# A change to a kernel

A Trainium2 kernel in Tile for eight cores. Each change is traced through the code before it is run; then its result is given, and at the end why.

## The inputs

From the reference program:

~~~python
D_MODEL = 1024
BATCH = 1
SEQ = 512
DEPTH = 1
CHUNK = 64
D_MIX = D_MODEL
D_LRU = D_MIX // 2
D_SGU = D_MIX - D_LRU
LRU_HEADS = 8
LRU_HEAD_DIM = D_LRU // LRU_HEADS
CONV_WIDTH = 4
LRU_C = 8.0
SGU_HEADS = 8
SGU_HEAD_DIM = D_SGU // SGU_HEADS
SGU_BLOCK = 128
N_GROUPS = 4
EXPERTS_PER_GROUP = 8
N_EXPERTS = N_GROUPS * EXPERTS_PER_GROUP
TOP_K = 2
D_EXPERT = D_MODEL // 2
MOE_BLOCK = 512
EPS = 1e-6
kernel_name = "hybrid_rglru_gmlp_hmoe_block"
_drawn_inputs = setup_float32
def setup_float32(seed: int = 0) -> dict:
    key = jax.random.key(0)
    ks = jax.random.split(key, 32)
    f32 = jnp.float32
    L = DEPTH
    nrm = lambda k, shape, scale: jax.random.normal(k, shape, f32) * scale
    gain = lambda k, shape: 1.0 + 0.01 * jax.random.normal(k, shape, f32)
    base = jax.random.uniform(ks[10], (L, D_LRU), f32, 0.9, 0.999) ** (1.0 / LRU_C)
    lru_lambda = jnp.log(base) - jnp.log1p(-base)
    return {
        "x": nrm(ks[0], (BATCH, SEQ, D_MODEL), 1.0),
        "c": nrm(ks[1], (BATCH, D_MODEL), 1.0),
        "ada_w": nrm(ks[2], (L, D_MODEL, 6 * D_MODEL), D_MODEL ** -0.5),
        "ada_b": nrm(ks[3], (L, 6 * D_MODEL), 0.01),
        "norm1_g": gain(ks[4], (L, D_MODEL)),
        "w_in": nrm(ks[5], (L, D_MODEL, 2 * D_MIX), D_MODEL ** -0.5),
        "conv_w": nrm(ks[6], (L, CONV_WIDTH, D_LRU), CONV_WIDTH ** -0.5),
        "conv_b": nrm(ks[7], (L, D_LRU), 0.01),
        "gate_a_w": nrm(ks[8], (L, LRU_HEADS, LRU_HEAD_DIM, LRU_HEAD_DIM), LRU_HEAD_DIM ** -0.5),
        "gate_a_b": nrm(ks[9], (L, D_LRU), 0.01),
        "gate_i_w": nrm(ks[11], (L, LRU_HEADS, LRU_HEAD_DIM, LRU_HEAD_DIM), LRU_HEAD_DIM ** -0.5),
        "gate_i_b": nrm(ks[12], (L, D_LRU), 0.01),
        "lru_lambda": lru_lambda,
        "sgu_ln_g": gain(ks[13], (L, D_SGU)),
        "sgu_ln_b": nrm(ks[14], (L, D_SGU), 0.01),
        "sgu_w": nrm(ks[15], (L, SGU_HEADS, SGU_BLOCK, SGU_BLOCK), SGU_BLOCK ** -0.5),
        "sgu_b": gain(ks[16], (L, SGU_HEADS, SGU_BLOCK)),
        "w_out": nrm(ks[17], (L, D_MIX, D_MODEL), D_MIX ** -0.5),
        "norm2_g": gain(ks[18], (L, D_MODEL)),
        "router_group_w": nrm(ks[19], (L, D_MODEL, N_GROUPS), D_MODEL ** -0.5),
        "router_group_b": nrm(ks[20], (L, N_GROUPS), 0.01),
        "router_expert_w": nrm(ks[21], (L, D_MODEL, N_EXPERTS), D_MODEL ** -0.5),
        "router_expert_b": nrm(ks[22], (L, N_EXPERTS), 0.01),
        "expert_w1": nrm(ks[23], (L, N_EXPERTS, D_MODEL, D_EXPERT), D_MODEL ** -0.5),
        "expert_w3": nrm(ks[24], (L, N_EXPERTS, D_MODEL, D_EXPERT), D_MODEL ** -0.5),
        "expert_w2": nrm(ks[25], (L, N_EXPERTS, D_EXPERT, D_MODEL), D_EXPERT ** -0.5),
        "final_g": gain(ks[26], (D_MODEL,)),
    }
def setup_float32(seed=0):
    import zlib
    import numpy as np
    out = dict(_drawn_inputs(seed))
    spreads = {}
    factors = {'norm1_g': 12.86,
     'conv_b': 28.624,
     'gate_a_b': 64.0,
     'gate_i_b': 195.792,
     'sgu_ln_g': 200.0,
     'sgu_ln_b': 200.0,
     'sgu_b': 64.0,
     'norm2_g': 35.219,
     'router_group_b': 29.417,
     'router_expert_b': 118.173,
     'final_g': 164.374}
    for name, (base, spread) in spreads.items():
        noise = np.random.default_rng([zlib.crc32(name.encode()), seed]).standard_normal(out[name].shape)
        drawn = base * np.exp(spread * noise) if base else spread * noise
        out[name] = __import__('jax').numpy.asarray(drawn.astype(out[name].dtype))
    for name, factor in factors.items():
        out[name] = (out[name] * factor).astype(out[name].dtype)
    return out
def setup_inputs():
    return {k: jnp.asarray(v).astype(jnp.bfloat16) for k, v in setup_float32(0).items()}
~~~

## The kernel

This version passes the check below. Parts that the changes do not touch are left out, as marked.

~~~python
import math
import concourse.bass as bass
from concourse import mybir
BF = mybir.dt.bfloat16
F32 = mybir.dt.float32
ACT = mybir.ActivationFunctionType
OP = mybir.AluOpType
AX = mybir.AxisListType
ENG = mybir.EngineType
EPS = 1e-6
CAP = 72
OFF = 128 - CAP
OV = 2 * CAP - 128
def input_shard_spec():
    ax = ("core_a", "core_b", "hbm")
    return {
        "expert_w1": (None, ax, None, None),
        "expert_w3": (None, ax, None, None),
        "expert_w2": (None, ax, None, None),
        "ada_w": (None, ax, None),
        "c": (None, ax),
        "gate_a_w": (None, ax, None, None),
        "gate_i_w": (None, ax, None, None),
        "sgu_w": (None, ax, None, None),
        "sgu_b": (None, ax, None),
        "conv_w": (None, None, ax),
        "conv_b": (None, ax),
        "gate_a_b": (None, ax),
        "gate_i_b": (None, ax),
        "lru_lambda": (None, ax),
        "sgu_ln_g": (None, ax),
        "sgu_ln_b": (None, ax),
    }
def kernel(tc, ins, outs):
    nc = tc.nc
    ins = {k: v[tuple(slice(None) for _ in v.shape)] for k, v in ins.items()}
    V, S, G, T = nc.vector, nc.scalar, nc.gpsimd, nc.tensor
    with tc.sbuf_pool(name="sb", bufs=1) as pool, tc.psum_pool(name="ps", bufs=8) as pp:
        def sb(name, shape, dt=F32, tag=None):
            return pool.tile(shape, dt, name=name, tag=tag or name)
        def bank(name, dt=F32):
            return pp.tile([128, 512 if dt == F32 else 1024], dt, name=name, tag="bank")
        loads = []
        def after(i, j):
            tc.add_manual_dep(i.ins, j.ins.name, mybir.DependencyInfo(mybir.DependencyClass.Sync, mybir.DependencyReason.DATA))
        def ld(out, in_, depth=None, eng=None):
            i = (eng or nc.sync).dma_start(out=out, in_=in_)
            if depth:
                if len(loads) >= depth:
                    after(i, loads[-depth])
                loads.append(i)
            return i
# ... lines 53 to 55 left out
        Yall = sb("Yall", [128, 8, 128], BF)
        h2a = [sb("h2a%d" % h, [128, 4, 512], BF) for h in range(2)]
        Wd = sb("Wd", [128, 4, 4])
        Yr = [sb("Yr%d" % h, [128, 4, 512], BF) for h in range(2)]
        outA_ = sb("outA", [128, 8, 512], BF)
        outA = [outA_[0:64], outA_[64:128]]
        with tc.collective(replica_groups=[list(range(8))],
                           shared_outs=[modA[:], modB[:], statA[:], Yall[:], h2a[0][:], h2a[1][:], Wd[:],
                                        Yr[0][:], Yr[1][:], outA_[:]],
                           sems=12) as cc, \
                tc.manual_schedule(engines={ENG.SP, ENG.PE, ENG.Activation, ENG.DVE, ENG.Pool}):
            def send(i, dst, src, rep=None, rea=None, sizes=None):
                kw = dict(repeat=rep) if rep else dict(rearrange=rea)
                if sizes:
                    kw["sizes"] = sizes
                return cc.remote_dma_broadcast_einops(dst, src, remote_sem=cc.sems[i], **kw)
            def got(i, inc, dst):
                cc.wait_inc(cc.sems[i], inc, acquire=[dst])
            ccol = sb("ccol", [128, 1], BF)
            ld(ccol[:], ins["c"].rearrange("a p -> p a"))
            ada = sb("ada", [128, 6144], BF)
            ld(ada[:, 0:2048], ins["ada_w"][0][:, 0:2048])
            pidS = nc.sync.partition_id()
            xt = sb("xt", [128, 4, 1024], BF)
            xv = ins["x"][0].rearrange("(n p) d -> p n d", p=128)
            ld(xt[:, 0:2], xv[:, 0:2])
            vecs = sb("vecs", [65, 128], BF)
            chv = sb("chv", [8, 64], BF)
# ... lines 84 to 88 left out
            def small():
                def l(out, in_):
                    ld(out, in_, eng=nc.scalar)
                l(vecs[0:48], ins["ada_b"][0].rearrange("(m p) -> m p", p=128))
                l(vecs[48:56], ins["norm1_g"][0].rearrange("(m p) -> m p", p=128))
                l(vecs[56:64], ins["norm2_g"][0].rearrange("(m p) -> m p", p=128))
                l(vecs[64:65], ins["sgu_b"][0])
            def small2():
                def l(out, in_):
                    ld(out, in_, eng=nc.gpsimd)
                l(chv[0:4], ins["conv_w"][0])
                for i, n in enumerate(("conv_b", "gate_a_b", "gate_i_b", "lru_lambda")):
                    l(chv[4 + i:5 + i], ins[n])
                l(gw[:, 0], ins["gate_a_w"][0, 0])
                l(gw[:, 1], ins["gate_i_w"][0, 0])
                l(sguw[:], ins["sgu_w"][0, 0])
                l(lngb[:, 0], ins["sgu_ln_g"].broadcast_to([128, 64]))
                l(lngb[:, 1], ins["sgu_ln_b"].broadcast_to([128, 64]))
                l(wr[:, :, 0:4], ins["router_group_w"][0].rearrange("(k p) g -> p k g", p=128))
                l(wr[:, :, 4:36], ins["router_expert_w"][0].rearrange("(k p) g -> p k g", p=128))
                l(rb[:, 0:4], ins["router_group_b"].broadcast_to([64, 4]))
                l(rb[:, 4:36], ins["router_expert_b"].broadcast_to([64, 32]))
            win = sb("win", [128, 8, 4, 64], BF)
            wv = ins["w_in"][0].rearrange("(k p) (q c) -> p k q c", p=128, q=4)
            lw = [ld(win[:, k], wv[:, k, :, bass.ds(pidS * 64, 64)]) for k in range(8)]
            ld(xt[:, 2:4], xv[:, 2:4])
            D = 4
            for i in range(4):
                ld(ada[:, 2048 + 1024 * i:3072 + 1024 * i], ins["ada_w"][0][:, 2048 + 1024 * i:3072 + 1024 * i], D)
            wout = sb("wout", [128, 8, 1024], BF)
            for rr in range(4):
                for h in range(2):
                    wo = ins["w_out"][0, 512 * h:512 * h + 512].rearrange("(r c) d -> c r d", c=64)
                    ld(wout[64 * h:64 * h + 64, 2 * rr:2 * rr + 2], wo[:, 2 * rr:2 * rr + 2], D)
            w1, w3, w2 = {}, {}, {}
            def loadw(e, tag1, tag3, gate=None):
                for dst, name, tag in ((w1, "w1", tag1), (w3, "w3", tag3)):
                    t = sb("%s_%d" % (name, e), [128, 8, 512], BF, tag=tag)
                    src = ins["expert_" + name][0, e].rearrange("(k p) f -> p k f", p=128)
                    for i in range(4):
                        ld(t[:, 2 * i:2 * i + 2], src[:, 2 * i:2 * i + 2], D)
                    dst[e] = t
            for e in range(3):
                loadw(e, "w1_%d" % e, "w3_%d" % e)
            wz = sb("wz", [128, 512], BF)
            V.memset(wz[:], 0.0)
            pw = bank("warm")
            def warm(n):
                for i in range(n):
                    T.matmul(pw[:], wz[:, 0:128], wz[:], start=True, stop=True)
            warm(8)
            S.preload_act_table_set("natural_log_exp_and_others")
            th = sb("th", [128, 1])
            S.activation(th[:], ccol[:], ACT.Exp, scale=-1.0)
            small()
            idf = sb("idf", [128, 128])
            G.memset(idf[:], 0.0)
            G.affine_select(out=idf[:], in_=idf[:], compare_op=OP.not_equal, fill=1.0, base=0,
                            pattern=[[-1, 128]], channel_multiplier=1)
            mh = sb("mh", [128, 4])
            V.memset(mh[:], -0.5)
            cst = sb("cst", [128, 2])
            V.memset(cst[:, 0:1], EPS)
            V.memset(cst[:, 1:2], 0.25)
            onesb = sb("onesb", [128, 128], BF)
            V.memset(onesb[:], 1.0)
            selw = sb("selw", [128, 112], BF)
            V.memset(selw[:], 0.0)
            psuv = bank("psuv")
            V.memset(psuv[:], 0.0)
            trib = sb("trib", [128, 128], BF)
            G.affine_select(out=trib[:], in_=onesb[:], compare_op=OP.is_gt, fill=0.0, base=0,
                            pattern=[[1, 128]], channel_multiplier=-1)
            iof = sb("iof", [128, 4, CAP], tag="P")
            iot = sb("iot", [128, 4, CAP], BF)
            iov = sb("iov", [128, 4, OV])
            for e in range(2):
                G.iota(iof[:, e::2], pattern=[[0, 2], [1 - 2 * e, CAP]], base=-256 + e * (CAP - 1), channel_multiplier=0, allow_small_or_imprecise_dtypes=True)
                G.iota(iov[:, e::2], pattern=[[0, 2], [1 - 2 * e, OV]], base=CAP - 1 if e else OFF, channel_multiplier=0, allow_small_or_imprecise_dtypes=True)
            G.tensor_copy(iot[:], iof[:])
            idb = sb("idb", [128, 128], BF)
            V.tensor_copy(idb[:], idf[:])
            sel16 = sb("sel16", [128, 16])
            V.tensor_reduce(out=sel16[:], in_=idf[:].rearrange("p (a b) -> p b a", b=16), axis=AX.X, op=OP.add)
            V.tensor_copy(selw[:, 48:64], sel16[:])
            V.tensor_scalar(th[:], th[:], 1.0, None, OP.add)
            V.reciprocal(th[:], th[:])
            cond2 = sb("cond2", [128, 2], BF)
            V.tensor_mul(cond2[:, 0:1], th[:], ccol[:])
            V.scalar_tensor_tensor(cond2[:, 1:2], th[:], ccol[:], cond2[:, 0:1], OP.mult, OP.subtract)
            psmA = bank("psmA")
            for m in range(16):
                im = T.matmul(psmA[:, 2 * m:2 * m + 2], ada[:, 128 * m:128 * m + 128], cond2[:], start=True, stop=True)
                if m == 0:
                    after(lw[2], im)
            partA = sb("partA", [128, 16])
            V.tensor_reduce(out=partA[:], in_=psmA[:, 0:32].rearrange("p (m t) -> p m t", t=2), axis=AX.X, op=OP.add)
            incA = send(0, modA[:], partA[:], rep="R p f -> S p R f")
            small2()
            warm(3)
            xT = sb("xT", [128, 8, 512], BF)
            ssq = sb("ssq", [128, 4])
            rstd = sb("rstd", [128, 4])
            junk = sb("junk", [128, 1024], BF)
            wp2 = sb("wp2", [128, 1024], BF, tag="hs")
            def turnx(nn, k, eng):
                pst = bank("pst", BF)
                for kk in range(2):
                    for n in range(2):
                        T.transpose(pst[:, 256 * kk + 128 * n:256 * kk + 128 * n + 128],
                                    xt[:, 2 * nn + n, 128 * (k + kk):128 * (k + kk) + 128], idb[:])
                eng(xT[:, k:k + 2, 256 * nn:256 * nn + 256], pst[:, 0:512].rearrange("p (a b) -> p a b", a=2))
            def ssqx(nn, n, eng):
                a = ssq[:, 2 * nn + n:2 * nn + n + 1]
                if eng is V:
                    V.scalar_tensor_tensor(wp2[:], xt[:, 2 * nn + n], 1.0, xt[:, 2 * nn + n], OP.mult, OP.mult, accum_out=a)
                else:
                    S.activation(junk[:], xt[:, 2 * nn + n], ACT.Square, accum_out=a)
            def rstdx(nn):
                r = rstd[:, 2 * nn:2 * nn + 2]
                S.activation(r, ssq[:, 2 * nn:2 * nn + 2], ACT.Ln, scale=1.0 / 1024, bias=cst[:, 0:1])
                S.activation(r, r, ACT.Exp, scale=-0.5)
            for k in range(0, 8, 2):
                turnx(0, k, V.tensor_copy if k != 2 else S.copy)
            ssqx(0, 0, S)
            ssqx(0, 1, S)
            psv = bank("psv", BF)
            T.transpose(psv[:, 0:65], vecs[:], idb[0:65, 0:65])
            cv = sb("cv", [128, 65])
            V.tensor_copy(cv[:], psv[:, 0:65])
            warm(4)
            psv2 = bank("psv2", BF)
            ch = sb("ch", [64, 8])
            winf = win[:].rearrange("p k q c -> p k (q c)")
# ... lines 223 to 226 left out
            got(0, incA, modA[:])
            V.tensor_reduce(out=mA[:], in_=modA[:].rearrange("p r f -> p f r"), axis=AX.X, op=OP.add)
            V.tensor_add(mA[:], mA[:], cv[:, 0:16])
            V.scalar_tensor_tensor(sg1[:], mA[:, 8:16], 1.0, cv[:, 48:56], OP.add, OP.mult)
            def hi(k):
                if k < 3:
                    V.tensor_scalar(wp[:, 0, k], winf[:, k], sg1[:, k:k + 1], None, OP.mult)
                else:
                    S.activation(wp[:, 0, k], winf[:, k], ACT.Copy, scale=sg1[:, k:k + 1])
            def lo(k):
                V.scalar_tensor_tensor(wp[:, 1, k], winf[:, k], sg1[:, k:k + 1], wp[:, 0, k], OP.mult, OP.subtract)
            def uvmm(k, ns):
                for n in ns:
                    for hl in range(2):
                        T.matmul(psuv[:, 128 * n:128 * n + 128], xT[:, k, 128 * n:128 * n + 128], wp[:, hl, k, 128:256],
                                 start=False, stop=(k == 7 and hl == 1), skip_group_check=True)
            psz = [bank("psz%d" % hf) for hf in range(2)]
            def zmm(k, hf):
                for hl in range(2):
                    T.matmul(psz[hf][:, 0:256], wp[:, hl, k, 0:128], xT[:, k, 256 * hf:256 * hf + 256],
                             start=(k == 0 and hl == 0), stop=(k == 7 and hl == 1))
            psR = bank("psR")
            Rb = sb("Rb", [128, 512])
            def rmm(hf):
                for n in (2 * hf, 2 * hf + 1):
                    T.matmul(psR[:, 128 * n:128 * n + 128], rstd[:, n:n + 1].broadcast_to([128, 128]), idf[:], start=True, stop=True)
            hi(0)
            hi(1)
# ... lines 255 to 261 left out
            for k in range(8):
# ... lines 263 to 269 left out
                if k == 5:
                    T.transpose(psv2[0:64, 0:8], chv[:], idb[0:8, 0:8])
            S.copy(Rb[:, 0:256], psR[:, 0:256])
            V.tensor_copy(ch[:], psv2[0:64, 0:8])
            nsp = sb("nsp", [64, 1])
# ... lines 275 to 279 left out
            ssqx(1, 1, V)
            psb2 = bank("psb2")
            for o in (0, 2):
                for k in range(8):
                    T.matmul(psb2[:, 128 + o:130 + o], winf[:, k, 64 * o:64 * o + 128], sh1[:, k], start=(k == 0), stop=(k == 7))
            rstdx(1)
            bch = sb("bch", [128, 4])
            V.tensor_reduce(out=bch[:, 0:2], in_=psb2[:, 128:132].rearrange("p (a b) -> p a b", a=2), axis=AX.X, op=OP.add)
            swk = sb("swk", [64, 1])
            V.tensor_reduce(out=swk[:], in_=ch[:, 0:4], axis=AX.X, op=OP.add)
            V.tensor_scalar(bch[:, 2:3], bch[:, 0:1], -1.0, None, OP.mult)
            cbias = sb("cbias", [64, 1])
# ... lines 292 to 301 left out
            xc = sb("xc", [64, 512])
# ... lines 303 to 308 left out
            Y = sb("Y", [128, 8, 128], BF)
            Yv = Y[:].rearrange("p s (h t) -> p s h t", h=2)
            H = [slice(0, 256), slice(256, 512)]
            def conv(hf):
                c, o = H[hf], 256 * hf
                V.tensor_mul(q[:, 3 + o:259 + o], psz[hf][:, 0:256], Rb[:, c])
                if hf == 0:
                    turnx(1, 0, S.copy)
                    turnx(1, 2, S.copy)
                S.activation(xc[:, c], q[0:64, 3 + o:259 + o], ACT.Identity, scale=ch[:, 3:4], bias=cbias[:])
                for k in range(3):
                    V.scalar_tensor_tensor(xc[:, c], q[0:64, o + k:o + k + 256], ch[:, k:k + 1], xc[:, c], OP.mult, OP.add)
            def geluz(hf):
                c, o = H[hf], 256 * hf
                S.activation(gg[:, c], q[64:128, 3 + o:259 + o], ACT.Gelu_apprx_tanh, bias=bch[64:128, 0:1])
            psgt = [None, None]
            def gatemm(hf):
                c = H[hf]
                psgt[hf] = bank("psgate")
                T.matmul(psgt[hf][0:64, 0:256], gw[:, 0], xcb[:, c], start=True, stop=True)
                T.matmul(psgt[hf][0:64, 256:512], gw[:, 1], xcb[:, c], start=True, stop=True)
            def gatetanh(hf):
                c = H[hf]
                S.activation(tr[:, c], psgt[hf][0:64, 0:256], ACT.Tanh, scale=0.5, bias=hb[:, 0:1])
                S.activation(ti[:, c], psgt[hf][0:64, 256:512], ACT.Tanh, scale=0.5, bias=hb[:, 1:2])
# ... lines 334 to 354 left out
            U, W = slice(0, 64), slice(64, 128)
# ... lines 356 to 453 left out
            mB = sb("mB", [128, 32])
# ... lines 455 to 463 left out
            for k in range(8):
                for hl in range(2):
                    T.matmul(psrb[0:64, 0:36], mBh[:, 8 + k, hl:hl + 1].broadcast_to([128, 64]), wr[:, k],
                             start=(k == 0 and hl == 0), stop=(k == 7 and hl == 1))
            rbias = sb("rbias", [64, 36])
            V.tensor_add(rbias[:], psrb[0:64, 0:36], rb[:])
# ... lines 470 to 475 left out
            h2 = [sb("h2_%d" % h, [64, 512], BF) for h in range(2)]
            psx = [bank("psx%d" % pc) for pc in range(4)]
            pslg = bank("pslg")
            psh = bank("psh", BF)
            for pc in range(4):
                for m in (2 * pc, 2 * pc + 1):
                    for r in range(8):
                        for hl in range(2):
                            T.matmul(psx[pc][:, 64 * (m % 2):64 * (m % 2) + 64], wout[:, r, 128 * m:128 * m + 128],
                                     Yall[:, r, 64 * hl:64 * hl + 64], start=(r == 0 and hl == 0), stop=(r == 7 and hl == 1))
            for pc in range(5):
                ms = slice(2 * pc, 2 * pc + 2)
                if pc < 4:
                    for m in (2 * pc, 2 * pc + 1):
                        V.scalar_tensor_tensor(x2T[:, m], psx[pc][:, 64 * (m % 2):64 * (m % 2) + 64], mB[:, m:m + 1], xTo[:, m], OP.mult, OP.add)
                    for m in (2 * pc, 2 * pc + 1):
                        S.activation(tb[:, 0, m], x2T[:, m], ACT.Copy, scale=sg2[:, m:m + 1])
                    S.activation(sq[:, ms], x2T[:, ms], ACT.Square)
                if pc:
                    for m in (2 * pc - 2, 2 * pc - 1):
                        V.scalar_tensor_tensor(tb[:, 1, m], x2T[:, m], sg2[:, m:m + 1], tb[:, 0, m], OP.mult, OP.subtract)
                if pc < 4:
                    G.tensor_copy(x2b[:, 0, ms], x2T[:, ms])
                    G.tensor_sub(x2b[:, 1, ms], x2T[:, ms], x2b[:, 0, ms])
            for pc in range(4):
                for m in range(2 * pc, 2 * pc + 2):
                    T.matmul(pslg[0:64, 64:65], sq[:, m], onesb[:, 0:1], start=(m == 0), stop=(m == 7), skip_group_check=True)
                for m in range(2 * pc, 2 * pc + 2):
                    T.transpose(psh[0:64, 128 * m:128 * m + 128], tb[:, 0, m], idb[:])
                for k in range(2 * pc, 2 * pc + 2):
                    for hl in range(2):
                        T.matmul(pslg[0:64, 0:36], tb[:, hl, k], wr[:, k], start=False, stop=(k == 7 and hl == 1), skip_group_check=True)
            rs2 = sb("rs2", [64, 1])
            S.activation(rs2[:], pslg[0:64, 64:65], ACT.Ln, scale=1.0 / 1024, bias=cst[0:64, 0:1])
            S.activation(rs2[:], rs2[:], ACT.Exp, scale=-0.5)
            lg = sb("lg", [64, 36])
            V.scalar_tensor_tensor(lg[:], pslg[0:64, 0:36], rs2[:], rbias[:], OP.mult, OP.add)
            iH = S.activation(h2[0][:], psh[0:64, 0:512], ACT.Copy, scale=rs2[:])
            incH = [None, None]
            incH[0] = send(4, h2a[0][:], h2[0][:], rep="R (j p) f -> S (R p) j f", sizes=dict(p=16))
            loadw(3, "xT", "xt")
            w2[2] = sb("w2_2", [128, 4, 1024], BF)
            w2[3] = sb("w2_3", [128, 4, 1024], BF)
            w2[0] = sb("w2_0", [128, 4, 1024], BF, tag="ada")
            w2[1] = sb("w2_1", [128, 4, 1024], BF, tag="wout")
            fg = sb("fg", [64, 1024], BF)
            ld(fg[:], ins["final_g"].unsqueeze(0).broadcast_to([64, 1024]))
            for h in range(2):
                for e in (2, 3, 0, 1):
                    src = ins["expert_w2"][0, e].rearrange("(k p) f -> p k f", p=128)
                    for i in range(2):
                        ld(w2[e][:, 2 * i:2 * i + 2, 512 * h:512 * h + 512], src[:, 2 * i:2 * i + 2, 512 * h:512 * h + 512], D)
            psf = [bank("psf%d" % h) for h in range(3)]
            gm = sb("gm", [64, 1])
            V.tensor_reduce(out=gm[:], in_=lg[:, 0:4], axis=AX.X, op=OP.max)
            gsel = sb("gsel", [64, 4])
            V.tensor_scalar(gsel[:], lg[:, 0:4], gm[:], 1.0, OP.is_ge, OP.subtract)
            ml = sb("ml", [64, 4, 8])
            V.scalar_tensor_tensor(ml[:], gsel[:].unsqueeze(2).broadcast_to([64, 4, 8]), 1e30,
                                   lg[:, 4:36].rearrange("p (g e) -> p g e", g=4), OP.mult, OP.add)
            mlf = ml[:].rearrange("p g e -> p (g e)")
            ngm = sb("ngm", [64, 1])
            V.tensor_scalar(ngm[:], gm[:], -1.0, None, OP.mult)
            t8 = sb("t8", [64, 8])
            V.max(t8[:], mlf)
            eg = sb("eg", [64, 4])
            den = sb("den", [64, 1])
            S.activation(eg[:], lg[:, 0:4], ACT.Exp, bias=ngm[:], accum_out=den[:])
            nt1 = sb("nt1", [64, 1])
            V.tensor_scalar(nt1[:], t8[:, 0:1], -1.0, None, OP.mult)
            ex = sb("ex", [64, 32])
            S.activation(ex[:], mlf, ACT.Exp, bias=nt1[:])
            e2 = sb("e2", [64, 1])
            V.scalar_tensor_tensor(ex[:], mlf, t8[:, 1:2], ex[:], OP.is_ge, OP.mult, accum_out=e2[:])
            V.tensor_mul(den[:], e2[:], den[:])
            V.reciprocal(den[:], den[:])
            Ws = sb("Ws", [64, 8, 4])
            iW = V.tensor_scalar(Ws[:], ex[:].rearrange("p (s e) -> p s e", s=8), den[:], None, OP.mult)
            incW = send(6, Wd[:], Ws[:], rea="R (j p) S f -> S (R p) j f", sizes=dict(p=16))
            S.activation(h2[1][:], psh[0:64, 512:1024], ACT.Copy, scale=rs2[:])
            incH[1] = send(5, h2a[1][:], h2[1][:], rep="R (j p) f -> S (R p) j f", sizes=dict(p=16))
            S.preload_act_table_set("silu_and_others")
            after(loads[41], iH)
            after(loads[42], iW)
            for m in range(8):
                for hl in range(2):
                    for rows, p in ((slice(0, 64), 0),) if m < 4 else ((slice(0, 32), 1), (slice(32, 64), 2)):
                        T.matmul(psf[p][rows, 128 * (m % 4):128 * (m % 4) + 128], x2b[:, hl, m, rows], idb[:], start=(m % 4 == 0 and hl == 0), stop=False, skip_group_check=True)
            warm(14)
            got(6, incW, Wd[:])
            Mb = sb("Mb", [128, 4, 4], BF)
            V.tensor_scalar(Mb[:], Wd[:], 0.0, None, OP.is_gt)
            psp = bank("psp")
            Mf = Mb[:].rearrange("p j e -> p (j e)")
            T.matmul(psp[:, 0:16], trib[:], Mf, start=True, stop=False, skip_group_check=True)
            for j in range(3):
                T.matmul(psp[:, 4 * j + 4:16].rearrange("p (a b) -> p a b", b=4), onesb[:],
                         Mb[:, j:j + 1].broadcast_to([128, 3 - j, 4]), start=False, stop=(j == 2), skip_group_check=True)
            for j in range(4):
                T.matmul(psp[:, 16:20], onesb[:], Mb[:, j], start=False, stop=(j == 3), skip_group_check=True)
            pos = sb("pos", [128, 4, 4], BF)
            posf = pos[:].rearrange("p j e -> p (j e)")
            V.scalar_tensor_tensor(posf, Mf, -256.0, psp[:, 0:16], OP.mult, OP.add)
            P = sb("P", [128, 4, 4, CAP], BF)
            for j in range(4):
                V.tensor_tensor(P[:, j], iot[:], pos[:, j].unsqueeze(2).broadcast_to([128, 4, CAP]), OP.is_equal)
            msk = sb("msk", [128, 4, OV], BF)
            V.tensor_tensor(msk[:], iov[:], psp[:, 16:20].unsqueeze(2).broadcast_to([128, 4, OV]), OP.is_lt)
            Pw = sb("Pw", [128, 4, 2, 128], BF, tag="win")
            Po = sb("Po", [128, 4, 2, OV], BF)
            for j in range(4):
                Pv = P[:, j].rearrange("p (a b) c -> p a b c", b=2)
                Wv = Wd[:, j].rearrange("p (a b) -> p a b", b=2)
                G.tensor_mul(Pw[:, j, :, 0:CAP], Pv[:, :, 0], Wv[:, :, 0:1].broadcast_to([128, 2, CAP]))
                G.tensor_mul(Pw[:, j, :, CAP:128], Pv[:, :, 1, OV:CAP], Wv[:, :, 1:2].broadcast_to([128, 2, CAP - OV]))
                G.tensor_mul(Po[:, j], Pv[:, :, 1, 0:OV], Wv[:, :, 1:2].broadcast_to([128, 2, OV]))
                G.tensor_add(Pw[:, j, :, OFF:CAP], Pw[:, j, :, OFF:CAP], Po[:, j])
            def win_(e):
                o = 128 * (e // 2) + OFF * (e % 2)
                return slice(o, o + CAP)
            XT = sb("XT", [128, 8, 256], BF, tag="wp")
            def gath(k, j, psg):
                for e in range(4):
                    T.matmul(psg[:, win_(e)], h2a[k // 4][:, j, 128 * (k % 4):128 * (k % 4) + 128], P[:, j, e],
                             start=(j == 0 and e == 0), stop=(j == 3), skip_group_check=True)
            def gout(k, psg):
                if k % 2:
                    V.tensor_scalar(XT[:, k], psg[:, 0:256], mB[:, 8 + k:9 + k], None, OP.add)
                else:
                    S.activation(XT[:, k], psg[:, 0:256], ACT.Identity, bias=mB[:, 8 + k:9 + k])
            got(4, incH[0], h2a[0][:])
            pg = [bank("psg") for k in range(4)]
            for j in range(4):
                for k in range(4):
                    gath(k, j, pg[k])
            for k in range(4):
                gout(k, pg[k])
            got(5, incH[1], h2a[1][:])
            for k in range(4, 8):
                psg = bank("psg")
                for j in range(4):
                    gath(k, j, psg)
                gout(k, psg)
            at = [sb("at%d" % e, [128, 4, CAP], BF) for e in range(4)]
            for e in range(4):
                ps1 = bank("ps1")
                ps3 = bank("ps3")
                for w, ps in ((w1, ps1), (w3, ps3)):
                    for fc in range(4):
                        for k in range(8):
                            T.matmul(ps[:, CAP * fc:CAP * fc + CAP], w[e][:, k, 128 * fc:128 * fc + 128], XT[:, k, win_(e)],
                                     start=(k == 0), stop=(k == 7))
                if e == 0:
                    PT = sb("PT", [128, 2, 512], BF, tag="gg")
                    for s in range(2):
                        psT = bank("psT", BF)
                        for j in range(4):
                            T.transpose(psT[:, 128 * j:128 * j + 128], Pw[:, j, s], idb[:])
                        S.copy(PT[:, s], psT[:, 0:512])
                sl = sb("sl%d" % (e % 2), [128, 4, CAP], tag="xc" if e % 2 else "q")
                S.activation(sl[:].rearrange("p a b -> p (a b)"), ps1[:, 0:4 * CAP], ACT.Silu)
                ov = slice(OFF, CAP) if e % 2 == 0 else slice(0, OV)
                V.tensor_mul(sl[:, :, ov], sl[:, :, ov], msk[:, e].unsqueeze(1).broadcast_to([128, 4, OV]))
                V.tensor_mul(at[e][:].rearrange("p a b -> p (a b)"), sl[:].rearrange("p a b -> p (a b)"), ps3[:, 0:4 * CAP])
            S.preload_act_table_set("natural_log_exp_and_others")
            yT = sb("yT", [128, 8, 256], BF, tag="w1_0")
            ye = sb("ye", [128, 2, 1024], BF, tag="w3_0")
            Yp = [sb("Yp%d" % h, [128, 4, 512], BF, tag="w%d_1" % (1 + 2 * h)) for h in range(2)]
            def down(ms):
                for m in ms:
                    ps2 = bank("ps2")
                    for e in range(4):
                        for fc in range(4):
                            T.matmul(ps2[:, win_(e)], w2[e][:, fc, 128 * m:128 * m + 128], at[e][:, fc],
                                     start=(e == 0 and fc == 0), stop=(fc == 3), skip_group_check=True)
                    if m % 2:
                        V.tensor_scalar(yT[:, m], ps2[:, 0:256], mB[:, 24 + m:25 + m], None, OP.mult)
                    else:
                        S.activation(yT[:, m], ps2[:, 0:256], ACT.Copy, scale=mB[:, 24 + m:25 + m])
            def turn(h):
                for s in range(2):
                    pst2 = bank("pst2", BF)
                    for m in range(4):
                        T.transpose(pst2[:, 128 * m:128 * m + 128], yT[:, 4 * h + m, 128 * s:128 * s + 128], idb[:])
                    (V.tensor_copy if s % 2 else S.copy)(ye[:, s, 512 * h:512 * h + 512], pst2[:, 0:512])
            incR = [None, None, None]
            def comb(h, js):
                for j in js:
                    psc = bank("psc")
                    for s in range(2):
                        T.matmul(psc[:], PT[:, s, 128 * j:128 * j + 128], ye[:, s, 512 * h:512 * h + 512], start=(s == 0), stop=(s == 1))
                    if j == 3 and h == 1:
                        V.tensor_copy(Yp[h][:, j, 0:256], psc[:, 0:256])
                        S.copy(Yp[h][:, j, 256:512], psc[:, 256:512])
                    else:
                        (V.tensor_copy if j % 2 else S.copy)(Yp[h][:, j], psc[:])
                    if h == 1 and j % 2:
                        i = j // 2
                        incR[1 + i] = send(8 + 3 * i, Yr[1][:, 2 * i:2 * i + 2], Yp[1][:, 2 * i:2 * i + 2], rea="R (S p) j f -> S (R p) j f", sizes=dict(p=16))
                if h == 0 and j == 3:
                    incR[0] = send(7, Yr[0][:], Yp[0][:], rea="R (S p) j f -> S (R p) j f", sizes=dict(p=16))
            down(range(6))
            turn(0)
            down(range(6, 8))
            comb(0, (0, 1))
            turn(1)
            comb(0, (2, 3))
            comb(1, range(4))
            fs = sb("fs", [64, 4])
            xo = sb("xo", [64, 512], tag="mul")
            ob = sb("ob", [128, 512], BF)
            got(7, incR[0], Yr[0][:])
            for j in range(4):
                T.matmul(psf[0][0:64], selw[:, 48 - 16 * j:112 - 16 * j], Yr[0][:, j], start=False, stop=(j == 3), skip_group_check=True)
            S.activation(junk[0:64, 0:512], psf[0][0:64], ACT.Square, accum_out=fs[:, 0:1])
            V.tensor_mul(xo[:], psf[0][0:64], fg[:, 0:512])
            V.tensor_scalar(fs[:, 1:2], fs[:, 0:1], 1.0 / 1024, EPS, OP.mult, OP.add)
            incO = []
            R2 = [slice(0, 32), slice(32, 64)]
            for i in range(2):
                got(8 + 3 * i, incR[1 + i], Yr[1][:, 2 * i:2 * i + 2])
                for j in range(2):
                    T.matmul(psf[1 + i][R2[i]], selw[:, 48 - 16 * j:80 - 16 * j], Yr[1][:, 2 * i + j], start=False, stop=(j == 1), skip_group_check=True)
            for i in range(2):
                rows = R2[i]
                S.activation(junk[rows, 0:512], psf[1 + i][rows], ACT.Square, accum_out=fs[rows, 2:3])
                S.activation(fs[rows, 2:3], fs[rows, 2:3], ACT.Ln, scale=1.0 / 1024, bias=fs[rows, 1:2])
                S.activation(fs[rows, 2:3], fs[rows, 2:3], ACT.Exp, scale=-0.5)
                if i:
                    S.activation(ob[64:96], xo[rows], ACT.Copy, scale=fs[rows, 2:3])
                V.scalar_tensor_tensor(ob[64 * i + 32:64 * i + 64], psf[1 + i][rows], fs[rows, 2:3], fg[rows, 512:1024], OP.mult, OP.mult)
                if not i:
# ... lines 708 to 710 left out
            for i in range(2):
                got(9 + i, incO[i], outA[i])
                for h in range(2):
                    nc.sync.dma_start(out=ov[i, h], in_=outA_[64 * i + 32 * h:64 * i + 32 * h + 32])
~~~

## The check

Each version is built for the chip and then run in the instruction-level simulator with its race detector on. The run must end, and the outputs must be finite and agree with the reference within bounds. A version can fail by a data race, a semaphore race, a deadlock, NaN or inf, wrong values, a read of memory that it has not written, or a refusal by the build. The simulator fills memory that was never written with NaN and refuses most reads of bytes that still belong to an earlier tile. Tile gives a tile its slot at its first write; tiles of one tag take their slots in the order in which the code first writes them, while other ready work may be reordered; a deadlock over slots is found when the kernel is built. The race detector takes semaphore waits and drains, with what follows from them, as order. Queue order serves between TensorE's matmuls and transposes, except in the row-tile case below; on another engine it does not order a compute instruction's write after an earlier compute instruction's read, whatever the distance. It also counts as data races, when nothing orders them, two engines on one PSUM bank and 32-partition quadrant, reads included; two matmuls from different row tiles of one tiling mode into one bank and quadrant; and two Pool instructions in which different Q7 cores both read or both write the same 16 partitions, the cores being counted from each operand's start partition. A wait on an engine's compute instruction covers its earlier compute instructions. Most reads of SBUF or PSUM bytes last written under another tensor's name are refused, padding included.

## Change 1, to the kernel above

~~~diff
--- before.py
+++ after.py
@@ -11,6 +11,7 @@
 CAP = 72
 OFF = 128 - CAP
 OV = 2 * CAP - 128
+LIM = 40
 def input_shard_spec():
     ax = ("core_a", "core_b", "hbm")
     return {
@@ -166,6 +167,10 @@
                 G.iota(iof[:, e::2], pattern=[[0, 2], [1 - 2 * e, CAP]], base=-256 + e * (CAP - 1), channel_multiplier=0, allow_small_or_imprecise_dtypes=True)
                 G.iota(iov[:, e::2], pattern=[[0, 2], [1 - 2 * e, OV]], base=CAP - 1 if e else OFF, channel_multiplier=0, allow_small_or_imprecise_dtypes=True)
             G.tensor_copy(iot[:], iof[:])
+            io8 = sb("io8", [1, 8])
+            G.iota(io8[:], pattern=[[64, 8]], base=0, channel_multiplier=0, allow_small_or_imprecise_dtypes=True)
+            one8 = sb("one8", [1, 8])
+            V.memset(one8[:], 1.0)
             idb = sb("idb", [128, 128], BF)
             V.tensor_copy(idb[:], idf[:])
             sel16 = sb("sel16", [128, 16])
@@ -581,11 +586,28 @@
                 V.tensor_tensor(P[:, j], iot[:], pos[:, j].unsqueeze(2).broadcast_to([128, 4, CAP]), OP.is_equal)
             msk = sb("msk", [128, 4, OV], BF)
             V.tensor_tensor(msk[:], iov[:], psp[:, 16:20].unsqueeze(2).broadcast_to([128, 4, OV]), OP.is_lt)
+            cnt = sb("cnt", [128, 20])
+            V.tensor_copy(cnt[:], psp[:, 0:20])
+            lim = sb("lim", [128, 4])
+            for e in range(2):
+                V.tensor_scalar(lim[:, e::2], cnt[:, 17 - e:20:2], float(CAP), -1.0, OP.min, OP.mult)
+            V.tensor_scalar(lim[:], lim[:], 128.0, float(LIM), OP.add, OP.min)
+            kept = sb("kept", [128, 4, 4])
+            V.tensor_tensor(kept[:], cnt[:, 0:16].rearrange("p (j e) -> p j e", j=4), lim[:].unsqueeze(1).broadcast_to([128, 4, 4]), OP.is_lt)
+            Wm = sb("Wm", [128, 4, 4])
+            V.tensor_mul(Wm[:], Wd[:], kept[:])
+            over = sb("over", [128, 4])
+            V.tensor_sub(over[:], cnt[:, 16:20], lim[:])
+            nrf = sb("nrf", [1, 2])
+            V.tensor_reduce(out=nrf[:, 0:1], in_=over[0:1], axis=AX.X, op=OP.max)
+            V.scalar_tensor_tensor(io8[:], io8[:], nrf[:, 0:1], one8[:], OP.is_lt, OP.mult, accum_out=nrf[:, 1:2])
+            nri = sb("nri", [1, 1], mybir.dt.int32)
+            V.tensor_copy(nri[:], nrf[:, 1:2])
             Pw = sb("Pw", [128, 4, 2, 128], BF, tag="win")
             Po = sb("Po", [128, 4, 2, OV], BF)
             for j in range(4):
                 Pv = P[:, j].rearrange("p (a b) c -> p a b c", b=2)
-                Wv = Wd[:, j].rearrange("p (a b) -> p a b", b=2)
+                Wv = Wm[:, j].rearrange("p (a b) -> p a b", b=2)
                 G.tensor_mul(Pw[:, j, :, 0:CAP], Pv[:, :, 0], Wv[:, :, 0:1].broadcast_to([128, 2, CAP]))
                 G.tensor_mul(Pw[:, j, :, CAP:128], Pv[:, :, 1, OV:CAP], Wv[:, :, 1:2].broadcast_to([128, 2, CAP - OV]))
                 G.tensor_mul(Po[:, j], Pv[:, :, 1, 0:OV], Wv[:, :, 1:2].broadcast_to([128, 2, OV]))
@@ -637,9 +659,77 @@
                 ov = slice(OFF, CAP) if e % 2 == 0 else slice(0, OV)
                 V.tensor_mul(sl[:, :, ov], sl[:, :, ov], msk[:, e].unsqueeze(1).broadcast_to([128, 4, OV]))
                 V.tensor_mul(at[e][:].rearrange("p a b -> p (a b)"), sl[:].rearrange("p a b -> p (a b)"), ps3[:, 0:4 * CAP])
+            Yov = sb("Yov", [128, 4, 1024], BF, tag="w3_0")
+            for j in range(4):
+                G.memset(Yov[:, j], 0.0)
+            nr = nc.values_load(nri[0:1, 0:1], engines=(ENG.DVE, ENG.PE, ENG.Activation, ENG.Pool, ENG.SP), min_val=0, max_val=8)
+            with tc.If(nr > 0):
+                posx = sb("posx", [128, 4, 4])
+                io64 = sb("io64", [128, 64], tag="iov")
+                G.iota(io64[:], pattern=[[1, 64]], base=0, channel_multiplier=0, allow_small_or_imprecise_dtypes=True)
+                V.tensor_scalar(posx[:], Wd[:], 0.0, 1e6, OP.is_gt, OP.mult)
+                V.tensor_add(posx[:], posx[:], cnt[:, 0:16].rearrange("p (j e) -> p j e", j=4))
+                V.tensor_sub(posx[:], posx[:], lim[:].unsqueeze(1).broadcast_to([128, 4, 4]))
+                V.tensor_scalar(posx[:], posx[:], 1e6, None, OP.subtract)
+                fA = sb("fA", [128, 4096], BF, tag="xt")
+                fB = sb("fB", [128, 4096], BF, tag="w1_0")
+                PTf = sb("PTf", [128, 2, 512], BF, tag="w1_1")
+                wf = [sb("wf%d" % i, [128, 4096], BF, tag=t) for i, t in enumerate(("w1_2", "w3_2", "xT"))]
+                XTf = fA[:, 0:2048].rearrange("p (k c) -> p k c", k=8)
+                yTf = fA[:, 2048:4096].rearrange("p (k c) -> p k c", k=8)
+                yef = fB[:, 0:2048].rearrange("p (s d) -> p s d", s=2)
+                Pf = fB[:, 2048:3072].rearrange("p (j c) -> p j c", j=4)
+                Pwf = fB[:, 3072:4096].rearrange("p (j c) -> p j c", j=4)
+                pf, pf1, pf3 = (bank("fb%d" % i) for i in range(3))
+                pt = bank("fbt", BF)
+                slf = sb("slf", [128, 256], tag="q")
+                atf = sb("atf", [128, 256], BF, tag="xc")
+                with tc.For_i(0, nr, 1):
+                    for j in range(4):
+                        V.tensor_tensor(Pf[:, j].rearrange("p (e c) -> p e c", e=4), io64[:].unsqueeze(1).broadcast_to([128, 4, 64]),
+                                        posx[:, j].unsqueeze(2).broadcast_to([128, 4, 64]), OP.is_equal)
+                        V.tensor_tensor(Pwf[:, j].rearrange("p (e c) -> p e c", e=4), Pf[:, j].rearrange("p (e c) -> p e c", e=4),
+                                        Wd[:, j].unsqueeze(2).broadcast_to([128, 4, 64]), OP.mult)
+                    V.tensor_scalar(posx[:], posx[:], 64.0, None, OP.subtract)
+                    for k in range(8):
+                        for j in range(4):
+                            T.matmul(pf[:, 0:256], h2a[k // 4][:, j, 128 * (k % 4):128 * (k % 4) + 128], Pf[:, j], start=(j == 0), stop=(j == 3))
+                        V.tensor_scalar(XTf[:, k], pf[:, 0:256], mB[:, 8 + k:9 + k], None, OP.add)
+                    for e in range(4):
+                        nc.sync.dma_start(out=wf[0][:].rearrange("p (k f) -> p k f", k=8), in_=ins["expert_w1"][0, e].rearrange("(k p) f -> p k f", p=128))
+                        nc.sync.dma_start(out=wf[1][:].rearrange("p (k f) -> p k f", k=8), in_=ins["expert_w3"][0, e].rearrange("(k p) f -> p k f", p=128))
+                        nc.sync.dma_start(out=wf[2][:].rearrange("p (k f) -> p k f", k=4), in_=ins["expert_w2"][0, e].rearrange("(k p) f -> p k f", p=128))
+                        for w, ps in ((wf[0], pf1), (wf[1], pf3)):
+                            for fc in range(4):
+                                for k in range(8):
+                                    T.matmul(ps[:, 64 * fc:64 * fc + 64], w[:, 512 * k + 128 * fc:512 * k + 128 * fc + 128], XTf[:, k, 64 * e:64 * e + 64],
+                                             start=(k == 0), stop=(k == 7))
+                        S.activation(slf[:], pf1[:, 0:256], ACT.Silu)
+                        V.tensor_mul(atf[:], slf[:], pf3[:, 0:256])
+                        for m in range(8):
+                            pf2 = pf
+                            for fc in range(4):
+                                T.matmul(pf2[:, 0:64], wf[2][:, 1024 * fc + 128 * m:1024 * fc + 128 * m + 128], atf[:, 64 * fc:64 * fc + 64],
+                                         start=(fc == 0), stop=(fc == 3))
+                            V.tensor_scalar(yTf[:, m, 64 * e:64 * e + 64], pf2[:, 0:64], mB[:, 24 + m:25 + m], None, OP.mult)
+                    for s in range(2):
+                        for h in range(2):
+                            for m in range(4):
+                                T.transpose(pt[:, 128 * m:128 * m + 128], yTf[:, 4 * h + m, 128 * s:128 * s + 128], idb[:])
+                            V.tensor_copy(yef[:, s, 512 * h:512 * h + 512], pt[:, 0:512])
+                        for j in range(4):
+                            T.transpose(pt[:, 128 * j:128 * j + 128], Pwf[:, j, 128 * s:128 * s + 128], idb[:])
+                        V.tensor_copy(PTf[:, s], pt[:, 0:512])
+                    for j in range(4):
+                        for h in range(2):
+                            pc = pf
+                            for s in range(2):
+                                T.matmul(pc[:], PTf[:, s, 128 * j:128 * j + 128], yef[:, s, 512 * h:512 * h + 512], start=(s == 0), stop=(s == 1))
+                            V.tensor_add(Yov[:, j, 512 * h:512 * h + 512], Yov[:, j, 512 * h:512 * h + 512], pc[:])
             S.preload_act_table_set("natural_log_exp_and_others")
-            yT = sb("yT", [128, 8, 256], BF, tag="w1_0")
-            ye = sb("ye", [128, 2, 1024], BF, tag="w3_0")
+            yy = sb("yy", [128, 4096], BF, tag="w1_0")
+            yT = yy[:, 0:2048].rearrange("p (k c) -> p k c", k=8)
+            ye = yy[:, 2048:4096].rearrange("p (s d) -> p s d", s=2)
             Yp = [sb("Yp%d" % h, [128, 4, 512], BF, tag="w%d_1" % (1 + 2 * h)) for h in range(2)]
             def down(ms):
                 for m in ms:
@@ -657,18 +747,14 @@
                     pst2 = bank("pst2", BF)
                     for m in range(4):
                         T.transpose(pst2[:, 128 * m:128 * m + 128], yT[:, 4 * h + m, 128 * s:128 * s + 128], idb[:])
-                    (V.tensor_copy if s % 2 else S.copy)(ye[:, s, 512 * h:512 * h + 512], pst2[:, 0:512])
+                    (V.tensor_copy if s % 2 and not h else S.copy)(ye[:, s, 512 * h:512 * h + 512], pst2[:, 0:512])
             incR = [None, None, None]
             def comb(h, js):
                 for j in js:
                     psc = bank("psc")
                     for s in range(2):
                         T.matmul(psc[:], PT[:, s, 128 * j:128 * j + 128], ye[:, s, 512 * h:512 * h + 512], start=(s == 0), stop=(s == 1))
-                    if j == 3 and h == 1:
-                        V.tensor_copy(Yp[h][:, j, 0:256], psc[:, 0:256])
-                        S.copy(Yp[h][:, j, 256:512], psc[:, 256:512])
-                    else:
-                        (V.tensor_copy if j % 2 else S.copy)(Yp[h][:, j], psc[:])
+                    V.tensor_add(Yp[h][:, j], psc[:], Yov[:, j, 512 * h:512 * h + 512])
                     if h == 1 and j % 2:
                         i = j // 2
                         incR[1 + i] = send(8 + 3 * i, Yr[1][:, 2 * i:2 * i + 2], Yp[1][:, 2 * i:2 * i + 2], rea="R (S p) j f -> S (R p) j f", sizes=dict(p=16))
~~~

### Trace

1. The hunks in order.
- `LIM = 40` is a new constant.
- `io8`, `one8`: [1,8] fp32 SBUF tiles, written by Pool and DVE.
- After `msk`: DVE tiles `cnt`, `lim`, `kept`, `Wm`, `over`, `nrf`, `nri`. `Wv` now comes from `Wm`.
- After the expert loop: `Yov` (tag `w3_0`), a register `nr`, and an `If` with a `For_i`. Its tiles use tags `posx`, `iov`, `xt`, `w1_0`, `w1_1`, `w1_2`, `w3_2`, `xT`, `q`, `xc`, plus four PSUM banks.
- `yT` and `ye` become views of `yy`, tag `w1_0`.
- `turn` moves one copy to ScalarE. `comb` evacuates with an add of `Yov`.

2. Is the slot limit computed for the right expert? In `lim[:, e::2], cnt[:, 17 - e:20:2]`, e=0 reads columns 17 and 19 (experts 1 and 3) into lim 0 and 2; e=1 reads 16 and 18 into lim 1 and 3. Each expert sees its pair partner. Then 128 - min(count, 72) is at least 56, so the min with 40 always gives 40. The shapes are two columns on both sides.

3. Which tokens stay on the main path? `psp[:, 0:16]` is an exclusive prefix: `trib` keeps column > partition, and `onesb` adds the earlier blocks j. `kept` is prefix < 40, and `Wm` zeroes the weight elsewhere, unrouted tokens included. Expert 0 uses columns 0..39 of a pair's 128 and expert 1, written backwards, 127 down to 88. The overlap 56..71 now carries zero weight in `Pw`. Positions 40..71 are still computed, with finite values, and meet zeros in `PT`. Nothing is counted twice there.

4. Does the extra path pick up exactly the rest? `posx` = 1e6·(Wd>0) + prefix - lim - 1e6. All integers are below 2^24, so fp32 is exact. A routed token at prefix 40 gives 0, at prefix 71 gives 31, at prefix 39 gives -1; an unrouted one is near -1e6. `io64` is 0..63, so trip 0 selects prefixes 40..103. Then `V.tensor_scalar(posx[:], posx[:], 64.0, None, OP.subtract)` makes prefix 104 the zero of trip 1. Selection is complete and disjoint.

5. Is the trip count right? `over` is count - 40, reduced over four experts on partition 0. `io8` is 0, 64, ..., 448; the number of entries below the maximum is the sum in `nrf[:, 1:2]`. A maximum of 0 gives 0, 1 gives 1, 64 gives 1, 65 gives 2. At 472, the greatest possible excess, all eight count. So 0..8 agrees with `min_val=0, max_val=8`. `one8` and `io8` are written before they are read, and the conversion to int32 is of an exact integer.

6. Operand legality. `cnt` copies fp32 from PSUM on DVE. Each later addition has at most one PSUM input: `V.tensor_add(Yp[h][:, j], psc[:], Yov...)`, the `Yov` accumulate with `pc`, and `slf` with `pf3`. The Trainium skill says a second PSUM input would read as zeros; none occurs. Pool touches only `io8`, `io64`, `Yov`, `nri` and the `Pw` work, all SBUF. The loads inside the loop are plain bf16 copies from SP, with no cast. No operand is illegal.

7. Do the reused slots hold still-live data? `Yov` takes `w3_0` after `w3[0]`, whose last matmul is at e=0. `fB` takes `w1_0` after `w1[0]`. `wf` takes `w1_2`, `w3_2` and `xT`, the last holding `w1[3]`; `fA` takes `xt`, holding `w3[3]`. All of those are last read in the main expert loop, earlier in program order. `io64` follows `iov`, last read by `msk`; both are 256 bytes. `slf` (1024 B) and `atf` (512 B) follow `sl0` and `sl1` (1152 B). Afterwards `yy` follows `fB`, and `Yp0` follows `PTf`, neither used after the `If`. First writes per tag run in code order, so no slot cycle appears.

8. Sizes of the views. 4096 bf16 is 8 KiB, equal to the [128,8,512] weight tiles. `XTf` and `yTf` take 2048 elements each; `yef` 2048, `Pf` and `Pwf` 1024 each: exactly 4096. In `yy`, `yT` 8×256 and `ye` 2×1024 also fill 4096. New space outside reused tags is only small tiles.

9. PSUM banks. `psf` holds three until the end. Four `fb` banks make seven of eight; earlier expert banks are done by their readers before reuse. `pf` serves the gather, the down product and the combine in turn, each read by DVE before the next start, and Tile orders these by tile. Could the starts in `pf1` clear a partial sum? Columns 64·fc finish all eight k before the next fc begins, so clearing the bank's bits harms nothing. The open `psf` groups sit in other banks.

10. Is every byte read in the loop written first? In trip 0, `Pf` and `Pwf` get four j of 256 columns; `XTf` eight k of 256; per expert, `wf` is loaded whole. `yTf` is filled for e=0..3, m=0..7 before the transposes. `yef` gets both s and both h; `PTf` both s. `wf[2]` index 1024·fc + 128·m + 128 ends at 4096 for fc=3, m=7. `slf` and `atf` are full [128,256]. The last trip rewrites the same, so no NaN source.

11. Values of the extra path: the bias `mB[:, 8+k]`, the scale `mB[:, 24+m]`, silu(w1)·w3 and w2 match the main path. An unused column gathers zero plus bias, stays finite, and meets zero weight in `Pwf`. A token with one expert kept and one over gets the sum through `Yov`. bf16 rounding of `Yov` and of the one sum adds roughly the error of outputs already sent in bf16.

12. Can the cores disagree? `nr` comes from each core's own `Wd`, so trips differ. Inside the `If` there is no `send` or `got`; the remote counts for `Yr` come after it on all cores. A slower core only delays. Peers may land `Yr` during the loop, into buffers nothing in the loop touches. `h2a` was acquired by both `got` calls before.

13. Control flow. Could a back-edge reset lose a wait? Tile's default loop back edge drains and uses two all-engine barriers around its reset, and `cc.sems` are the collective's own. All five engines are named in `values_load`, so each has the bound. `nri` is written by DVE and read from a tracked tile. Several tiles have their first write inside the loop body while declared outside it; the slot wait there is met by work before the loop, so it holds on each trip. How the builder places that wait is not shown, which leaves some doubt.

14. The activation table: Silu in the loop runs after the `silu_and_others` preload and before the natural-log preload, which follows the `If`. Copies fit in either set.

15. `comb` and `turn`: the removed split copy had no explicit wait. `Yp` rows j are fully written before the sends at j=1 and j=3. `Yov` is zeroed on Pool for all j, so with `nr` = 0 it adds zero.

16. Weighing. No certain fault was found. The riskiest access is the reuse of weight slots by tiles first written in the dynamic loop, closed by the expert matmuls preceding the `If` and by the full barrier at the back edge. Residual risk lies in the builder's handling of the loop. The forecast is a pass.

Verdict before the run: it passes the check (chance of passing: 64 in 100).

### Result

The version passed the check.

## Why change 1 passed

A near version deadlocked:

~~~text
concourse.bass_interp.DeadlockException: Deadlock detected!
Tile pf_1600 (needed by I-1563, BassTileConditionalBlock from kernel.py::666) is waiting for a slot of tag 'bank' of pool 'ps' (bufs=8); only 3 of that tag's slots are held (by psf0_976, psf1_977, psf2_978), but this control-flow block can't start until as many are free as its body uses.
If the tiles on a line above must be live at the same time, raise bufs= for their tag or give some of them another tag.
Core 0, ins I-2192, InstLoadActFuncSet from kernel.py::731 deadlocked waiting for instruction I-1563, BassTileConditionalBlock from kernel.py::666 to start in instruction I-2192
[cut]
~~~

From that version to this one:

~~~diff
--- before.py
+++ after.py
@@ -681,4 +681,6 @@
                 Pf = fB[:, 2048:3072].rearrange("p (j c) -> p j c", j=4)
                 Pwf = fB[:, 3072:4096].rearrange("p (j c) -> p j c", j=4)
+                pf, pf1, pf3 = (bank("fb%d" % i) for i in range(3))
+                pt = bank("fbt", BF)
                 slf = sb("slf", [128, 256], tag="q")
                 atf = sb("atf", [128, 256], BF, tag="xc")
@@ -691,5 +693,4 @@
                     V.tensor_scalar(posx[:], posx[:], 64.0, None, OP.subtract)
                     for k in range(8):
-                        pf = bank("pf")
                         for j in range(4):
                             T.matmul(pf[:, 0:256], h2a[k // 4][:, j, 128 * (k % 4):128 * (k % 4) + 128], Pf[:, j], start=(j == 0), stop=(j == 3))
@@ -699,5 +700,4 @@
                         nc.sync.dma_start(out=wf[1][:].rearrange("p (k f) -> p k f", k=8), in_=ins["expert_w3"][0, e].rearrange("(k p) f -> p k f", p=128))
                         nc.sync.dma_start(out=wf[2][:].rearrange("p (k f) -> p k f", k=4), in_=ins["expert_w2"][0, e].rearrange("(k p) f -> p k f", p=128))
-                        pf1, pf3 = bank("pf1"), bank("pf3")
                         for w, ps in ((wf[0], pf1), (wf[1], pf3)):
                             for fc in range(4):
@@ -708,5 +708,5 @@
                         V.tensor_mul(atf[:], slf[:], pf3[:, 0:256])
                         for m in range(8):
-                            pf2 = bank("pf2")
+                            pf2 = pf
                             for fc in range(4):
                                 T.matmul(pf2[:, 0:64], wf[2][:, 1024 * fc + 128 * m:1024 * fc + 128 * m + 128], atf[:, 64 * fc:64 * fc + 64],
@@ -715,9 +715,7 @@
                     for s in range(2):
                         for h in range(2):
-                            pt = bank("ptf", BF)
                             for m in range(4):
                                 T.transpose(pt[:, 128 * m:128 * m + 128], yTf[:, 4 * h + m, 128 * s:128 * s + 128], idb[:])
                             V.tensor_copy(yef[:, s, 512 * h:512 * h + 512], pt[:, 0:512])
-                        pt = bank("ptf", BF)
                         for j in range(4):
                             T.transpose(pt[:, 128 * j:128 * j + 128], Pwf[:, j, 128 * s:128 * s + 128], idb[:])
@@ -725,5 +723,5 @@
                     for j in range(4):
                         for h in range(2):
-                            pc = bank("pcf")
+                            pc = pf
                             for s in range(2):
                                 T.matmul(pc[:], PTf[:, s, 128 * j:128 * j + 128], yef[:, s, 512 * h:512 * h + 512], start=(s == 0), stop=(s == 1))
~~~

The place where it could most easily have broken is PSUM bank slots inside the control-flow block. The pool is `tc.psum_pool(name="ps", bufs=8)`, and `psf0`, `psf1` and `psf2` hold three slots until the end, since their final matmuls and reads come after the block. Five remain.

The deciding rule comes from the near version's message: a control-flow block "can't start until as many are free as its body uses". That version called `bank(...)` inside the loop body: by count 8 for `pf`, 8 for `pf1` and `pf3`, 32 for `pf2`, 6 for `ptf` and 8 for `pcf`, 62 calls under six names. How the builder totals them is not printed, but its need exceeded the five free slots, though only three were held. Block I-1563 could not start, and I-2192 waited on it.

The passing version allocates once, with `pf, pf1, pf3 = (bank("fb%d" % i) for i in range(3))` and `pt = bank("fbt", BF)`, and reuses them through `pf2 = pf` and `pc = pf`. Four plus three is seven of eight. The reuse is sound because each product in `pf` is read by DVE before the next `start`, an order that Tile keeps through the shared tile.

On a chip. No chip run of this version is shown, and a pass in the simulator leaves that open.

The trace in hindsight. The forecast was right. Step 9 decided it: "Four `fb` banks make seven of eight", which recounts correctly as 3 + 4. It lacked the rule that, as the message puts it, a block "can't start until as many are free as its body uses", so it did not see why allocating once matters. Step 16 ranked weight-slot reuse as the riskiest access, while the near version failed on the bank count. Step 13 left open how the builder places slot waits for tiles first written in the loop; the pass settles that this build accepts them. The trip counts up to 8 in step 5 are not all shown by this run: trips other than those this input takes are not run.

To carry over. When a change puts a Tile `If` or loop around code that allocates PSUM tiles, add the slots the whole body needs to those held across the block by tiles that the body does not use, and compare the sum with `bufs`: a sum within `bufs` lets the block start.
